# A change to a kernel

A Trainium2 kernel in Tile. Each change is traced through the code before it is run; then its result is given, and at the end why.

## The inputs

From the reference program:

~~~python
D_MODEL = 1024
BATCH = 1
SEQ = 256
DEPTH = 1
MIX_WIDTH = 256
CONV_K = 3
GMLP_GROUPS = 4
GMLP_CHUNK = 128
HEAD_DIM = 64
SB_HEADS = MIX_WIDTH // HEAD_DIM
FOX_HEADS = MIX_WIDTH // HEAD_DIM
Q_BLOCK = 128
N_BRANCH = 4
FFN_HIDDEN = -(-8 * D_MODEL // (3 * 256)) * 256
EPS = 1e-6
IN_SPLIT_SIZES = (MIX_WIDTH, MIX_WIDTH, MIX_WIDTH, 2 * MIX_WIDTH, MIX_WIDTH, MIX_WIDTH, MIX_WIDTH,
                  MIX_WIDTH, MIX_WIDTH, MIX_WIDTH, FOX_HEADS, N_BRANCH * D_MODEL)
N_IN = sum(IN_SPLIT_SIZES)
GRID_W = 64
CTX_LEN = 256
N_HEADS = 8
HEAD_DIM_2 = D_MODEL // 16
QK_W = N_HEADS * 2 * HEAD_DIM_2
V_W = N_HEADS * 2 * HEAD_DIM_2
ATTN_SCALE = HEAD_DIM_2 ** -0.5
ROT_FREQS = HEAD_DIM_2 // 4
ROPE_BASE = 10000.0
LAMBDA_STD = 0.1
F_GROUPS = 4
F_GROUP_DIM = D_MODEL // 8
F_W = F_GROUPS * F_GROUP_DIM
Q_OFF = 0
K_OFF = Q_OFF + QK_W
V_OFF = K_OFF + QK_W
F_OFF = V_OFF + V_W
GA_OFF = F_OFF + F_W
GF_OFF = GA_OFF + D_MODEL
PROJ_W = GF_OFF + D_MODEL
N_GROUPS = 4
def setup_inputs(seed=0):
    out = dict(first_inputs(seed))
    for name, value in second_inputs(seed + 1).items():
        if name != "x":
            out[name + "_2"] = value
    return out
def setup_inputs(seed=0):
    import zlib
    import numpy as np
    out = dict(_drawn_inputs(seed))
    spreads = {}
    factors = {'gmlp_ln_g': 5.027,
     'gmlp_ln_b': 8.0,
     'fox_q_norm_g': 7.164,
     'fox_k_norm_g': 6.886,
     'b_mod_2': 3.91,
     'norm1_g_2': 8.0,
     'norm2_g_2': 7.775,
     'lam_q1_2': 64.0,
     'lam_k1_2': 64.0,
     'lam_q2_2': 6.037,
     'lam_k2_2': 5.57,
     'subln_g_2': 8.0,
     'b_router_group_2': 8.0,
     'b_router_expert_2': 8.0,
     'final_g_2': 8.15}
    for name, (base, spread) in spreads.items():
        noise = np.random.default_rng([zlib.crc32(name.encode()), seed]).standard_normal(out[name].shape)
        drawn = base * np.exp(spread * noise) if base else spread * noise
        out[name] = __import__('jax').numpy.asarray(drawn.astype(out[name].dtype))
    for name, factor in factors.items():
        out[name] = (out[name] * factor).astype(out[name].dtype)
    return out
~~~

## The kernel

This version passes the check below. Parts that the changes do not touch are left out, as marked.

~~~python
import math
from contextlib import ExitStack
import numpy as np
import concourse.bass as bass
import concourse.tile as tile
from concourse import mybir
F32 = mybir.dt.float32
F32R = mybir.dt.float32r
BF = mybir.dt.bfloat16
I32 = mybir.dt.int32
AF = mybir.ActivationFunctionType
OP = mybir.AluOpType
AX = mybir.AxisListType
PSUM = bass.MemoryType.PSUM
EPS = 1e-6
D = 1024
# ... lines 17 to 23 stand in the diff
    parts = []
    parts.append(np.eye(128))
    parts.append((p[None, :] < p[:, None]).astype(np.float64))
    parts.append((p[:, None] <= p[None, :]).astype(np.float64))
    fm = float(np.finfo(np.float32).max)
    parts.append(np.where(p[None, :] <= p[:, None], fm, -fm))
    parts.append(np.broadcast_to(np.arange(CAP)[None, :], (128, CAP)))
    parts.append((p[:, None] < p[None, :]).astype(np.float64))
    ad = 2 * np.pi * ((p[:, None] * p[None, :]) % 128) / 128
    parts.append(np.concatenate([np.cos(ad), np.sin(ad)], 1) / math.sqrt(128))
    n = np.arange(256)
    an = 2 * np.pi * ((n[:, None] * n[None, :]) % 256) / 256
    cn = (np.cos(an) / 16.0).reshape(2, 128, 256).transpose(1, 0, 2).reshape(128, 512)
    sn = (-np.sin(an) / 16.0).reshape(2, 128, 256).transpose(1, 0, 2).reshape(128, 512)
    parts += [cn, sn]
    f32 = np.float32
    inv = (f32(1.0) / (f32(10000.0) ** (np.arange(16, dtype=f32) / f32(16)))).astype(f32)
# ... lines 41 to 46 left out
    parts.append(rp)
# ... lines 48 to 51 left out
def laid_out(v):
# ... lines 53 to 60 left out
    rows = [v[n] for n, _ in ROWS]
    return {"cols": np.ascontiguousarray(np.concatenate(cols, 1)),
            "rows": np.concatenate([np.asarray(r).reshape(-1) for r in rows])}
COLS = {"ident": (0, 128), "norm_mix_g": (128, 8), "norm_ffn_g": (136, 8), "norm1_g_2": (144, 8), "norm2_g_2": (152, 8),
# ... lines 65 to 70 left out
def body(tc, ins, consts, out, dbg=None, cap=CAP):
    nc = tc.nc
    ctx = ExitStack()
    E = ctx.enter_context
    g = {k: v for k, v in ins.items()}
    dbg = dbg or {}
    cst = E(tc.tile_pool(name="cst", bufs=1))
    raw = E(tc.tile_pool(name="raw", bufs=4))
    hl = E(tc.tile_pool(name="hl", bufs=4))
    pa = E(tc.tile_pool(name="pa", bufs=4, space=PSUM))
    px = E(tc.tile_pool(name="px", bufs=4, space=PSUM))
    def f32(ap):
        return ap.bitcast(F32)
    def A4():
        return pa.tile([128, 512], F32, name="acc")
    def X4(parts=128):
        return px.tile([128, 512], F32, name="aux")
# ... lines 88 to 90 left out
    mm = nc.tensor.matmul
# ... lines 92 to 95 left out
    def act(o, i, f=AF.Copy, **k):
        return nc.scalar.activation(o, i, f, **k)
    tt = nc.vector.tensor_tensor
    ts = nc.vector.tensor_scalar
    stt = nc.vector.scalar_tensor_tensor
    def split(src, hi, lo, scale=None):
        if scale is None:
            act(hi, src)
            tt(lo, src, f32(hi), op=OP.subtract)
        else:
            return act(hi, src, scale=scale), stt(lo, src, scale, f32(hi), op0=OP.mult, op1=OP.subtract)
    xt = cst.tile([128, 2, D], F32, name="xt")
    pk = cst.tile([128, COLS["wr"][0]], F32, name="pk")
    ck = cst.tile([128, COFF[C_DD] - 128], F32, name="ck")
    def cc_(i):
        return ck[:, COFF[i] - 128:COFF[i + 1] - 128]
    def pc(nm):
        return pk[:, COLS[nm][0]:COLS[nm][0] + COLS[nm][1]]
    with tc.high_priority(offset=4 * PRIO):
# ... lines 115 to 117 left out
    ident = pc("ident")
# ... lines 119 to 122 left out
    def col(nm, j):
        return pc(nm)[:, j:j + 1]
    mhalf = cst.tile([128, 32], F32, name="mhalf")
    nc.gpsimd.memset(mhalf, -0.5)
    ones = cst.tile([128, 128], F32, name="ones")
# ... lines 128 to 131 left out
    def rms_rstd(src, nm, junk):
        ss = cst.tile([128, 2], F32, name="ss" + nm)
        act(ta(junk, 0), ta(src, 0), AF.Square, accum_out=ss[:, 0:1])
        stt(ta(junk, 1), ta(src, 1), 1.0, ta(src, 1), op0=OP.mult, op1=OP.mult, accum_out=ss[:, 1:2])
        ms = cst.tile([128, 2], F32, name="ms" + nm)
        rs = cst.tile([128, 2], F32, name="rs" + nm)
        for c in ((slice(0, 1), slice(1, 2)) if nm == "m" else (slice(0, 2),)):
            ts(ms[:, c], ss[:, c], 1.0 / D, EPS, op0=OP.mult, op1=OP.add)
            first[0] = rsqrt(rs[:, c], ms[:, c])
        return rs
    def norm_T(src, nm, A, B, hi, lo, T=None, inplace=False):
        own = ExitStack()
        done = []
        if T is None:
            pool = own.enter_context(tc.tile_pool(name="nrm", bufs=1, reuse_waits="tile"))
            def T(name, shape, dt=F32, bufs=2):
                return pool.tile(shape, dt, name=name, bufs=bufs)
        if inplace:
            xn = src
            rs = rms_rstd(src, nm, [T("mw", [128, D]) for _ in range(2)])
        else:
            xn = [T("xn", [128, D]) for _ in range(2)]
            rs = rms_rstd(src, nm, xn)
        for t in range(2):
            ts(xn[t], ta(src, t), rs[:, t:t + 1], None, op0=OP.mult)
        for kt in range(8):
            p = X4()
            for t in range(2):
                nc.tensor.transpose(p[:, t * 128:t * 128 + 128], xn[t][:, kt * 128:kt * 128 + 128], ident)
            if B is None:
                done.append(split(p[:, :256], ka(hi, kt), ka(lo, kt), scale=A(kt)))
            else:
                y = T("yT", [128, 256], bufs=2)
                act(y, p[:, :256], AF.Identity, scale=A(kt), bias=B(kt))
                split(y, ka(hi, kt), ka(lo, kt))
        own.close()
        return done
    ring = [lambda: raw.tile([128, 2048], F32, name="raw")] * 4
    prio = [0]
    after = []
    class W:
        def __init__(self, rv, width):
            a = rv.shape[1]
            self.sa = max(1, 1024 // width)
# ... lines 176 to 185 stand in the diff
                            st.enter_context(tc.issue_after(x.ins))
                    act(h, rv[:, a0:a0 + n])
                    tt(l, rv[:, a0:a0 + n], f32(h), op=OP.subtract)
                self.h.append(h)
                self.l.append(l)
        def __call__(self, k, cs=slice(None)):
            i, r = divmod(k, self.sa)
            return self.h[i][:, r, cs], self.l[i][:, r, cs]
    def fetch(parts, width, r=None):
        a = parts[0][0].shape[1]
        with tc.high_priority(offset=prio[0]):
            if r is None:
                ring.append(ring.pop(0))
                r = ring[-1]()
            rv = r[:, :a * width].rearrange("p (a n) -> p a n", a=a)
            for ap, c0 in parts:
                nc.sync.dma_start(rv[:, :, c0:c0 + ap.shape[2]], ap)
        return rv
    def wload(parts, width, split_=True, rv=None):
        rv = fetch(parts, width) if rv is None else rv
        with tc.high_priority(offset=prio[0]):
            return W(rv, width) if split_ else rv
    def mm3(ps, L, R, start, stop):
        (lh, ll), (rh, rl) = L, R
        mm(ps, lh, rh, start=start, stop=False, skip_group_check=True)
        mm(ps, lh, rl, start=False, stop=False, skip_group_check=True)
        mm(ps, ll, rh, start=False, stop=stop, skip_group_check=True)
    def kview(ap):
        return ap.rearrange("(k p) n -> p k n", p=128)
# ... lines 215 to 220 left out
    def tok_steps(X, view, specs, width, nk=8, cut=None):
        xh, xl = X
        ps = [A4() for _ in range(2)]
        kt = 0
        per = cut or (2048 // width if width in (256, 512, 1024) else 4)
        while kt < nk:
            n = min(per, nk - kt)
            w_ = wload([(view[:, kt:kt + n, c0:c0 + w], o) for c0, w, o in specs], width)
            ks = [(k, t) for k in range(n) for t in range(2)]
            if kt + n == nk:
                ks.sort(key=lambda x: x[1])
            for i, (k, t) in enumerate(ks):
                s = slice(t * 128, t * 128 + 128)
                mm3(ps[t][:, :width], (ka(xh, kt + k)[:, s], ka(xl, kt + k)[:, s]), w_(k),
# ... lines 235 to 240 left out
    def feat_steps(X, view, c0, nk=8):
        xh, xl = X
        ps = [A4() for _ in range(2)]
        for kt in range(0, nk, 4):
            w_ = wload([(view[:, kt:kt + 4, c0:c0 + 512], 0)], 512)
            for k in range(4):
                for j in range(4):
                    js = slice(j * 128, j * 128 + 128)
                    mm3(ps[j // 2][:, (j % 2) * 256:(j % 2) * 256 + 256], w_(k, js),
# ... lines 250 to 264 left out
    ctmp = cst.tile([128, 2, 8], F32, name="ctmp")
    act(ctmp, csil, AF.Tanh, scale=0.5)
    stt(csil, ctmp, 1.0, csil, op0=OP.add, op1=OP.mult)
# ... lines 268 to 271 left out
    def mod_acc(ch, T):
# ... lines 273 to 280 left out
        for kt in range(0, 8, n):
            r = T("mw", [128, n, 512])
            nc.sync.dma_start(r, wm[:, kt:kt + n, ch * 512:ch * 512 + 512])
            for v in range(2 if ch < 4 else 1):
                ac = mods[ch, v]
                for k in range(kt, kt + n):
                    w, c = r[:, k - kt], csil[:, v, k:k + 1]
                    if k == 0:
                        act(ac, w, scale=c)
                    elif v:
                        pr = T("pr", [128, 512])
                        act(pr, w, scale=c)
                        nc.gpsimd.tensor_tensor(ac, ac, pr, op=OP.add)
                    else:
                        stt(ac, w, c, ac, op0=OP.mult, op1=OP.add)
    def mod_fin(ch, T):
        for v in range(2 if ch < 4 else 1):
            ac = mods.pop((ch, v))
# ... lines 299 to 304 left out
            if ch < 4 or 6 <= ch < 10:
                p = X4()
                for j in range(4):
                    nc.tensor.transpose(p[:, j * 128:j * 128 + 128], ac[:, j * 128:j * 128 + 128], ident)
                o = v * 48 + ch * 4
                md = T("md", [128, 4], bufs=2)
                nc.vector.tensor_reduce(md, p.rearrange("p (j k) -> p j k", j=4), axis=AX.X, op=OP.add)
                tt(modc[:, o:o + 4], modc[:, o:o + 4], md, op=OP.add)
    def acol(nm, o, dst):
        stt(dst, modc[:, o:o + 8], 1.0, pc(nm), op0=OP.add, op1=OP.mult)
    A1 = cst.tile([128, 8], F32, name="A1")
    AC = cst.tile([128, 8], F32, name="AC")
    A2c = cst.tile([128, 8], F32, name="A2c")
    def c1(t, j):
        return t[:, j:j + 1]
    xh = cst.tile([128, 8, S], F32R, name="xh")
    xl = cst.tile([128, 8, S], F32R, name="xl")
    X = (xh, xl)
    with tc.high_priority(offset=3 * PRIO):
        done = norm_T(xt, "m", lambda k: col("norm_mix_g", k), None, xh, xl)
    prio[0] = PRIO
# ... lines 326 to 333 stand in the diff
    with tc.issue_after(first[0].ins):
        nc.gpsimd.tensor_copy(trib, cc_(C_TRIS))
        nc.gpsimd.tensor_copy(identb, ident)
        nc.gpsimd.memset(oneb, 1.0)
    wv = kview(g["w_in"][0])
    w2v = kview(g["w_in_2"][0])
    cx_ = E(tc.tile_pool(name="cx", bufs=1))
    ch_ = cx_.tile([128, 8, S], F32R, name="ch")
    cl_ = cx_.tile([128, 8, S], F32R, name="cl")
    with tc.tile_pool(name="mix", bufs=1, reuse_waits="tile") as mx:
        def T(name, shape, dt=F32, bufs=1):
            n = int(np.prod(shape[1:])) * 4
            if 1536 < n <= 2080 and name not in ("ac", "pr"):
                return mx.tile(shape, dt, name=name, tag="m2", bufs=15)
            if name in ("ac", "mw", "ct", "pr"):
                return mx.tile(shape, dt, name=name, bufs=2)
            return mx.tile(shape, dt, name=name, bufs=bufs)
# ... lines 351 to 363 left out
        yT = [(T(f"yh{i}", [128, 2, S], F32R), T(f"yl{i}", [128, 2, S], F32R)) for i in range(4)]
        wcT = T("wcT", [128, 4, 128])
        p = X4()
        for i in range(4):
            nc.tensor.transpose(p[:, i * 128:i * 128 + 128], wsp[:, i], ident)
        tt(wcT, p.rearrange("p (g t) -> p g t", g=4), caus[:, None, :].to_broadcast([128, 4, 128]), op=OP.mult)
        ps = feat_proj(X, wv, 1280)
        sqT = T("sqT", [128, 2, S])
        skT = T("skT", [128, 2, S])
        act(sqT, ps[0].rearrange("p (j t) -> p j t", j=2))
        nc.vector.tensor_copy(skT, ps[1].rearrange("p (j t) -> p j t", j=2))
        ps = tok_proj(X, wv, [(1792, 512, 0)], 512)
# ... lines 376 to 380 left out
        def headsq(p, t, i):
            sq = T("hsq", [128, 256])
            act(sq, p, AF.Square)
            nc.vector.tensor_reduce(ssq[:, i, t], sq.rearrange("p (h d) -> p h d", h=4), axis=AX.X, op=OP.add)
# ... lines 385 to 389 left out
        def sb_scores(h):
            j, b = h // 2, (h % 2) * 64
            z = X4()
            mm(z[:, 0:128], sqT[b:b + 64, j, 0:128], skT[b:b + 64, j, 0:128], start=True, stop=True, skip_group_check=True)
            mm(z[:, 128:384], sqT[b:b + 64, j, 128:256], skT[b:b + 64, j, 0:256], start=False, stop=True, skip_group_check=True)
            be = T("sbw", [128, 384], bufs=2)
            act(be, z[:, :384], AF.Tanh, scale=0.0625)
# ... lines 397 to 409 left out
        def pvT(nm, h):
            w = W_[nm, h]
            p = X4()
            for i in range(3):
                nc.tensor.transpose(p[:, i * 128:i * 128 + 128], w[:, i * 128:i * 128 + 128], ident)
            wt = T("wT", [128, 384], bufs=2)
            act(wt, p[:, :384])
            wTs[nm, h] = wt
        def pv(nm, j, v, y):
            p = X4()
            for e in range(2):
                wt = wTs[nm, 2 * j + e]
                o = e * 256
                vs = slice(j * 128, j * 128 + 128)
                mm(p[:, o:o + 256], v[:, 0, vs], wt[:, 0:256], start=e == 0, stop=False, skip_group_check=True)
                mm(p[:, o + 128:o + 256], v[:, 1, vs], wt[:, 256:384], start=False, stop=True, skip_group_check=True)
            for e in range(2):
                b = e * 64
                split(p[b:b + 64, e * 256:e * 256 + 256], y[0][b:b + 64, j], y[1][b:b + 64, j])
        def four_heads(scores, nm, v, y, step):
# ... lines 430 to 432 left out
            for h in range(4):
                pvT(nm, h)
# ... lines 435 to 437 left out
                if h % 2:
                    pv(nm, h // 2, v, y)
        vv = T("vv", [128, 2, 256])
        fx = T("fx", [128, 2, 4])
        def fill_s():
            ps = yield from tok_steps(X, wv, [(1024, 256, 0), (2816, 4, 256)], 260)
# ... lines 444 to 447 left out
            ps = yield from tok_steps(X, wv, [(2304, 512, 0)], 512)
# ... lines 449 to 455 left out
        def gelu2(x_, o, shape):
            s = T("gs", shape, bufs=2)
# ... lines 458 to 460 left out
            act(s, s, AF.Tanh, scale=math.sqrt(2.0 / math.pi))
            stt(o, s, 1.0, x_, op0=OP.add, op1=OP.mult)
        def fill_f():
            ps = yield from feat_steps(X, wv, 0)
            act(cb, ps[0].rearrange("p (j t) -> p j t", j=2))
            act(cc, ps[1].rearrange("p (j t) -> p j t", j=2))
            ps = yield from feat_steps(X, wv, 512)
            tt(xc[:, :, 2:S + 2], cc, ps[0].rearrange("p (j t) -> p j t", j=2), op=OP.mult)
            gelu2(ps[1].rearrange("p (j t) -> p j t", j=2), u2, [128, 2, 256])
        cb = T("cb", [128, 2, S])
        cc = T("cc", [128, 2, S])
        xc = T("xc", [128, 2, S + 2])
        nc.gpsimd.memset(xc[:, :, 0:2], 0.0)
        u2 = T("u2", [128, 2, S])
# ... lines 475 to 477 left out
        stt(nab, fx, -1.0, fx, op0=OP.mult, op1=OP.min)
# ... lines 479 to 481 left out
        stt(lf, fx, 0.0, nab, op0=OP.min, op1=OP.subtract)
# ... lines 483 to 542 left out
        st = T("st", [128, 2, 8])
# ... lines 544 to 562 left out
        tt(cc, cc, cb, op=OP.mult)
# ... lines 564 to 588 left out
        def branch(n, gts, first):
            wb = g["w_branch"][0, n].rearrange("(k p) m -> p k m", p=128)
            w_ = wload([(wb, 0)], 1024)
            for q in range(4):
# ... lines 593 to 598 left out
                pv_ = p.rearrange("p (e t) -> p e t", e=2)
                gs = gts[q // 2][:, q % 2 * 2:q % 2 * 2 + 2]
# ... lines 601 to 628 left out
    post = E(tc.tile_pool(name="post", bufs=1, reuse_waits="tile"))
    G1, G2 = [post.tile([128, D], F32, name=n) for n in ("G1", "G2")]
    BA = post.tile([128, 2, D], F32, name="BA")
# ... lines 632 to 634 left out
    with hd2 as at:
        def T(name, shape, dt=F32, bufs=1):
            n = int(np.prod(shape[1:])) * 4
            if n > 4096:
                return at.tile(shape, dt, name=name, tag="t8", bufs=1)
            if n > 2048:
                return at.tile(shape, dt, name=name, tag="t4", bufs=8)
            if name[:2] == "vl":
                return at.tile(shape, dt, name=name, tag="vl", bufs=2)
            if n > 1024:
                return at.tile(shape, dt, name=name, tag="t2", bufs=6)
            return at.tile(shape, dt, name=name, bufs=bufs)
# ... lines 647 to 661 left out
        acc = [A4() for _ in range(4)]
        def ffn_in(c):
            gp, up = X4(), X4()
            for kt in range(0, 8, 4):
                w_ = wload([(fi[:, kt:kt + 4, c * 256:c * 256 + 256], 0),
# ... lines 667 to 672 left out
            th = T("th", [128, 512])
# ... lines 674 to 679 left out
        def ffn_out(c, H):
            hh, hlo = H
            w_ = wload([(fo[:, 2 * c:2 * c + 2, :], 0)], 1024)
            for k in range(2):
                for t in range(2):
                    ks = slice(k * 256 + t * 128, k * 256 + t * 128 + 128)
                    for n in range(2):
                        ns = slice(n * 512, n * 512 + 512)
# ... lines 688 to 708 left out
        stt(A2, A2, 1.0, g2b, op0=OP.add, op1=OP.mult)
# ... lines 710 to 735 left out
        def half(ps, w_, k0, feat):
            for k in range(k0, k0 + 4):
                for i in range(2):
                    r = slice(i * 128, i * 128 + 128)
                    if feat:
                        L, R = w_(k, r), (xh[:, k], xl[:, k])
                    else:
                        L, R = (xh[:, k, r], xl[:, k, r]), w_(k)
                    mm3(ps[:, i * 256:i * 256 + 256], L, R, k == 0 and i == 0, k == 7)
        def proj(c0, mid=None, feat=False):
            ps = A4()
            w_ = wload([(w2v[:, :, c0:c0 + 256], 0)], 256)
# ... lines 748 to 778 left out
        hdT = post.tile([128, 8, S], F32, name="hd")
# ... lines 780 to 794 left out
            qk = post.tile([128, 4, 512], F32R, name=("q0", "q1")[c % 2])
# ... lines 796 to 802 left out
            cxt = cx_.tile([128, 4, 512], F32R, name=("ch", "cl")[c % 2])
# ... lines 804 to 811 left out
        def heads(c, step):
            r = QKV[c]
            Q, C = r["Q"], r["C"]
# ... lines 815 to 818 left out
            def maps(n):
                j, t = divmod(n, 2)
                qs = slice(j * 256 + t * 128, j * 256 + t * 128 + 128)
                ks = slice(j * 256, j * 256 + 256)
# ... lines 823 to 828 left out
                st_ = T("sst", [128, 8], bufs=4)
# ... lines 830 to 839 left out
            def turned(n):
# ... lines 841 to 846 left out
                o = slice(t * 128, t * 128 + 128)
                split(p.rearrange("p (k q) -> p k q", k=4), aT[j][0][:, :, o], aT[j][1][:, :, o])
            def attended(j):
                if j == 0:
                    hv.append(A4())
                p = hv[0]
                for k in range(4):
                    v = V[k // 2]
                    cs = slice(k % 2 * 256 + j * 128, k % 2 * 256 + j * 128 + 128)
                    mm3(p[:, j * 256:j * 256 + 256], (v[0][:, cs], v[1][:, cs]), (aT[j][0][:, k], aT[j][1][:, k]), j == 0 and k == 0, k == 3)
            hv = []
            for w in ORDER[c > 0].split():
# ... lines 859 to 870 left out
            for n in range(4):
                mm(p[:, n:n + 1], sq[:, n * 128:n * 128 + 128], ones[:, 0:1], start=n == 0, stop=True, skip_group_check=True)
# ... lines 873 to 880 left out
            for n in range(4):
                mm(p[:, n * 128:n * 128 + 128], hs[:, 8 + n:9 + n].to_broadcast([128, 128]), ident, start=n == 0, stop=True, skip_group_check=True)
            stt(o, o, sg, p, op0=OP.mult, op1=OP.mult)
        def chain(*gs):
            for x in gs:
                yield from x
        fills = [chain(qkv(1), four(0)), chain(qkv(2), four(1)), chain(qkv(3), gates(gf, 4608, 0)), chain(*[gates(gf, 4608, i) for i in range(1, 4)])]
        for _ in qkv(0):
            pass
        for c in range(4):
            heads(c, lambda: next(fills[c], None))
            for _ in fills[c]:
                pass
        fT = fT[0]
        ring += [lambda n=n: cx_.tile([128, 2048], F32R, name=n).bitcast(F32) for n in ("ch", "cl")]
        ring += [lambda n=n: post.tile([128, 2048], F32R, name=n).bitcast(F32) for n in ("q0", "q1")]
        fth = T("fth", [128, 4, S], F32R)
        ftl = T("ftl", [128, 4, S], F32R)
        cn = cb_(C_CN).rearrange("p (k n) -> p k n", k=2)
        sn = cb_(C_SN).rearrange("p (k n) -> p k n", k=2)
        for gg in range(4):
            y12 = T("y12", [128, 2, 256])
            p = X4()
            for t in range(2):
                mm(p[:, t * 256:t * 256 + 256], fT[:, gg, t * 128:t * 128 + 128], cb_(C_DD), start=t == 0, stop=True, skip_group_check=True)
            act(y12, p.rearrange("p (t c) -> p t c", t=2))
            p = X4()
            for k in range(2):
                mm(p[:, 0:256], y12[:, k, 0:128], cn[:, k], start=k == 0, stop=False, skip_group_check=True)
                mm(p[:, 0:256], y12[:, k, 128:256], sn[:, k], start=False, stop=k == 1, skip_group_check=True)
            split(p[:, 0:256], fth[:, gg], ftl[:, gg])
        wa = kview(g["w_attn_out_2"][0])
        wf = kview(g["w_four_out_2"][0])
        for c in range(2):
            ps = feat_proj((fth, ftl), wf, c * 512, nk=4)
            for i in range(2):
                gs = gf[c][:, 2 * i:2 * i + 2]
                stt(gs, gs, 1.0, ps[i].rearrange("p (j t) -> p j t", j=2), op0=OP.add, op1=OP.mult)
        for _ in chain(*[gates(ga, 3584, i) for i in range(4)]):
            pass
        for h in range(8):
            split(hdT[:, h], xh[:, h], xl[:, h])
        ring.append(lambda: post.tile([128, 2048], F32, name="hd"))
        show("attnT", f32(xh))
        show("fourT", f32(fth))
        yh = [T("yh", [128, 4, S], F32R) for _ in range(2)]
        yl = [T("yl", [128, 4, S], F32R) for _ in range(2)]
        for c in range(2):
            ps = feat_proj(X, wa, c * 512)
            for i in range(2):
                s2 = slice(2 * i, 2 * i + 2)
                g1_, g2_ = ga[c][:, s2], gf[c][:, s2]
                stt(g1_, g1_, 1.0, ps[i].rearrange("p (j t) -> p j t", j=2), op0=OP.add, op1=OP.mult)
                tt(g1_, g1_, g2_, op=OP.add)
                split(g1_, yh[c][:, s2], yl[c][:, s2], scale=0.5)
        wo2 = kview(g["w_out_2"][0])
        router_weights()
        xa = [T("xa", [128, D]) for _ in range(2)]
        cuts = (512, 256, 256)
        ss = cst.tile([128, len(cuts), 2], F32, name="ss2")
        pl = X4()
        def residual(c, c0, t, p):
            cs = slice(c0, c0 + cuts[c])
            m_ = T("mo", [128, 512])[:, :cuts[c]]
            tt(m_, p, G1[:, cs], op=OP.mult)
            tt(xt[:, t, cs], xt[:, t, cs], m_, op=OP.add)
            act(m_, xt[:, t, cs], AF.Square, accum_out=ss[:, c, t:t + 1])
        def logits(c, c0, t):
            n = cuts[c]
            p = X4()
            for k in range(n // 128):
                nc.tensor.transpose(p[:, k * 128:k * 128 + 128], xt[:, t, c0 + k * 128:c0 + k * 128 + 128], ident)
            x_ = T("xT", [128, 512])
            act(x_[:, :n], p[:, :n])
            for k in range(n // 128):
                kt = c0 // 128 + k
                mm(pl[:, t * 20:t * 20 + 20], x_[:, k * 128:k * 128 + 128], wr[:, kt], start=kt == 0 and t == 0, stop=kt == 7, skip_group_check=True)
            cs = slice(c0, c0 + n)
            tt(xa[t][:, cs], xt[:, t, cs], A2[:, cs], op=OP.mult)
        c0, late = 0, None
        for c, n in enumerate(cuts):
            last = c == len(cuts) - 1
            ps = tok_proj((yh, yl), wo2, [(c0, n, 0)], n, mid=late, cut=8 if last else 4)
            with tc.high_priority(offset=2 * PRIO if last else 0):
                for t in range(2):
                    residual(c, c0, t, ps[t][:, :n])
                    if last:
# ... lines 968 to 971 left out
        def stay_warm(t, n=256):
            mm(scrap[0:2, 0:n], t, G2[:, 0:n], start=True, stop=True, skip_group_check=True)
        with tc.high_priority(offset=2 * PRIO):
            ms = cst.tile([128, 2], F32, name="ms2")
            rs = cst.tile([128, 2], F32, name="rs2")
            rt = cst.tile([128, 2, 20], F32, name="rt")
            xnh = xh.rearrange("p (t k) s -> p t (k s)", t=2)
            xnl = xl.rearrange("p (t k) s -> p t (k s)", t=2)
            for t in range(2):
                c = slice(t, t + 1)
                nc.vector.tensor_reduce(ms[:, c], ss[:, :, t], axis=AX.X, op=OP.add)
                ts(ms[:, c], ms[:, c], 1.0 / D, EPS, op0=OP.mult, op1=OP.add)
                rsqrt(rs[:, c], ms[:, c])
                stt(rt[:, t], pl[:, t * 20:t * 20 + 20], rs[:, c], brow, op0=OP.mult, op1=OP.add)
                stay_warm(rt[:, t, 0:2])
                stt(xa[t], xa[t], rs[:, c], B2, op0=OP.mult, op1=OP.add)
                stay_warm(xa[t][:, 0:2])
                rounded = act(xnh[:, t], xa[t])
                tt(xnl[:, t], xa[t], f32(xnh[:, t]), op=OP.subtract)
                stay_warm(f32(xnl[:, t, 0:2]))
    show("x1", xt)
    NE, EH = 16, 512
    with tc.tile_pool(name="moe", bufs=1, reuse_waits="tile") as mo:
        def T(name, shape, dt=F32, bufs=1, tag=""):
            return mo.tile(shape, dt, name=name, bufs=bufs, tag=tag)
# ... lines 997 to 1002 stand in the diff
        def first_max(l, n, nm, op, out=None):
            m = T(nm + "m", [128, 2])
            nc.vector.reduce_max(m, l, axis=AX.X)
            stay_warm(m)
            c = T(nm + "c", [128, 2, n])
            for t in range(2):
                stt(c[:, t], l[:, t], m[:, t:t + 1], kio[:, 0:n], op0=OP.is_equal, op1=OP.mult)
            ix = T(nm + "i", [128, 2])
            nc.vector.reduce_max(ix, c, axis=AX.X)
            if nm != "r2":
                stay_warm(ix)
            tt(c, c, ix[:, :, None].to_broadcast([128, 2, n]), op=op)
            return m, c
        mg_, N = first_max(lg, 4, "rg", OP.is_lt)
        lem = T("lem", [128, 2, 4, 4])
        stt(lem, N[:, :, :, None].to_broadcast([128, 2, 4, 4]), -1e30, le.rearrange("p t (g e) -> p t g e", g=4), op0=OP.mult, op1=OP.add)
# ... lines 1019 to 1022 left out
        nc.vector.reduce_sum(wg, eg, axis=AX.X)
# ... lines 1024 to 1026 left out
        stt(lemf, O1, -3e30, lemf, op0=OP.mult, op1=OP.add)
        m2, O2 = first_max(lemf, 16, "r2", OP.is_equal)
        selb = T("selb", [128, 2, 16], BF)
        tt(selb, O1, O2, op=OP.add)
        sel = T("sel", [128, 2, 16])
        tt(sel, O1, O2, op=OP.add)
# ... lines 1033 to 1035 left out
        act(T("sw", [128, 2]), w12[:, 0], AF.Silu)
# ... lines 1037 to 1040 left out
        gate = cst.tile([128, 2, 16], F32, name="gate")
        tt(gate, O1, w12[:, 1][:, :, None].to_broadcast([128, 2, 16]), op=OP.mult)
        tt(O2, O2, w12[:, 2][:, :, None].to_broadcast([128, 2, 16]), op=OP.mult)
        tt(gate, gate, O2, op=OP.add)
        show("gate", gate)
        g3 = T("g3", [128, 2, 16, 3], BF)
        gr = T("gr", [128, 2, 16])
        nc.vector.tensor_copy(g3[:, :, :, 0], gate)
        tt(gr, gate, g3[:, :, :, 0], op=OP.subtract)
        nc.vector.tensor_copy(g3[:, :, :, 1], gr)
        tt(gr, gr, g3[:, :, :, 1], op=OP.subtract)
        nc.vector.tensor_copy(g3[:, :, :, 2], gr)
        p = X4()
        mm(p[:, 0:16], trib, selb[:, 0], start=True, stop=True, skip_group_check=True)
        mm(p[:, 16:32], oneb, selb[:, 0], start=False, stop=False, skip_group_check=True)
        mm(p[:, 16:32], trib, selb[:, 1], start=False, stop=True, skip_group_check=True)
        mm(p[:, 32:48], oneb, selb[:, 0], start=False, stop=False, skip_group_check=True)
        mm(p[:, 32:48], oneb, selb[:, 1], start=False, stop=True, skip_group_check=True)
        rk = cst.tile([128, 2, 16], F32, name="rk")
        stt(rk, p[:, 0:32].rearrange("p (t e) -> p t e", t=2), 1.0, sel, op0=OP.add, op1=OP.mult)
        ts(rk, rk, -1.0, None, op0=OP.add)
        cnt = T("cnt", [128, 1])
        nc.vector.reduce_max(cnt, p[:, 32:48], axis=AX.X)
        cnti = cst.tile([128, 1], I32, name="cnti")
        nc.vector.tensor_copy(cnti, cnt)
        if cap < CAP:
            ov = T("ov", [128, 2, 16])
            ts(ov, rk, float(cap), 1000.0, op0=OP.is_ge, op1=OP.mult)
            tt(rk, rk, ov, op=OP.add)
# ... lines 1070 to 1208 stand in the diff
        def rstd(t):
            for n, x_, o, _ in halves(t):
                act(o, x_, AF.Square, accum_out=fs[:, t, n:n + 1])
            tt(fs[:, t, 2:3], fs[:, t, 0:1], fs[:, t, 1:2], op=OP.add)
            ts(fs[:, t, 2:3], fs[:, t, 2:3], 1.0 / D, EPS, op0=OP.mult, op1=OP.add)
            rsqrt(fs[:, t, 3:4], fs[:, t, 2:3])
        def normed():
            r0, r1 = fs[:, 0, 3:4], fs[:, 1, 3:4]
            for n, x_, o, f_ in halves(0):
                stt(o, x_, r0, f_, op0=OP.mult, op1=OP.mult)
            (_, xa_, oa, fa), (_, xb, ob, fb) = halves(1)
            tt(ob, xb, fb, op=OP.mult)
            act(ob, ob, scale=r1)
            stt(oa, xa_, r1, fa, op0=OP.mult, op1=OP.mult)
        for t in range(2):
            for n in range(2):
                cs = slice(n * 512, n * 512 + 512)
                tt(xt[:, t, cs], xt[:, t, cs], acc[2 * t + n], op=OP.add)
# ... lines 1227 to 1238 stand in the diff
                p = X4()
                for t in range(2):
                    nc.tensor.transpose(p[:, t * 128:t * 128 + 128], xf[:, t, kt * 128:kt * 128 + 128], ident)
                act(yT_[:, kt], p[:, :256])
            for e in range(NE):
                w1 = kview(g["w_exp_gate_2"][0, e])
                w3 = kview(g["w_exp_up_2"][0, e])
                w2 = kview(g["w_exp_down_2"][0, e])
                GU = []
                for w in (w1, w3):
                    ps = [A4(), A4()]
                    for kt in range(0, 8, 4):
                        wt = wload([(w[:, kt:kt + 4], 0)], 512, split_=False)
                        for k in range(4):
                            for j in range(4):
# ... lines 1254 to 1260 stand in the diff
                    stt(hv, hv, 1.0, GU[0][i], op0=OP.add, op1=OP.mult)
                    stt(hv, hv, 0.5, GU[1][i], op0=OP.mult, op1=OP.mult)
                Y = [X4() for _ in range(4)]
                for kt in range(0, 4, 2):
                    wt = wload([(w2[:, kt:kt + 2], 0)], 1024, split_=False)
                    for k in range(2):
                        for t in range(2):
                            for n in range(2):
                                mm(Y[2 * t + n], hd_[:, kt + k, t * 128:t * 128 + 128], wt[:, k, n * 512:n * 512 + 512],
                                   start=kt + k == 0, stop=kt + k == 3, skip_group_check=True)
                for t in range(2):
                    for n in range(2):
                        cs = slice(n * 512, n * 512 + 512)
                        m_ = T("mo3", [128, 512], bufs=2, tag="yeh")
                        stt(m_, Y[2 * t + n], go[:, t, e:e + 1], G2[:, cs], op0=OP.mult, op1=OP.mult)
                        tt(xt[:, t, cs], xt[:, t, cs], m_, op=OP.add)
            for t in range(2):
                rstd(t)
            normed()
        for t in range(2):
            for n in (range(2) if t == 0 else (1, 0)):
                cs = slice(n * 512, n * 512 + 512)
                (nc.sync, nc.scalar)[n].dma_start(out[0, t * 128:t * 128 + 128, cs], oo[:, t, cs])
    ctx.close()
_INS = ["x", "norm_mix_g", "w_in", "w_conv", "w_spatial", "b_spatial", "gmlp_ln_g", "gmlp_ln_b", "fox_q_norm_g",
# ... lines 1286 to 1288 left out
        "w_router_expert_2", "b_router_expert_2", "w_exp_gate_2", "w_exp_up_2", "w_exp_down_2", "final_g_2"]
def kernel(**inputs):
# ... lines 1291 to 1303 left out
    out = nc.dram_tensor("out_0_dram", (1, S, D), F32, kind="ExternalOutput").ap()
# ... lines 1305 to 1308 left out
~~~

## The check

Each version is built for the chip and then run in the instruction-level simulator with its race detector on. The run must end, and the outputs must be finite and agree with the reference within bounds. A version can fail by a data race, a semaphore race, a deadlock, NaN or inf, wrong values, a read of memory that it has not written, or a refusal by the build. The simulator fills memory that was never written with NaN and refuses most reads of bytes that still belong to an earlier tile. Tile gives a tile its slot at its first write; tiles of one tag take their slots in the order in which the code first writes them, while other ready work may be reordered; a deadlock over slots is found when the kernel is built.

## Change 1, to the kernel above

~~~diff
--- before.py
+++ after.py
@@ -17,7 +17,6 @@
 S = 256
 CAP = 64
 PRIO = 1200
-NSPLIT = {}
 C_IDENT, C_STRICT, C_CAUS, C_MIN, C_IOTA, C_TRIS, C_DD, C_CN, C_SN, C_ROPE = range(10)
 def host_consts():
     p = np.arange(128)
@@ -176,10 +175,9 @@
             self.h, self.l = [], []
             for i, a0 in enumerate(range(0, a, self.sa)):
                 n = min(self.sa, a - a0)
-                h = hl.tile([128, 1024], F32R, name="wh")
-                l = hl.tile([128, 1024], F32R, name="wl")
-                h = h[:, :n * width].rearrange("p (a n) -> p a n", a=n)
-                l = l[:, :n * width].rearrange("p (a n) -> p a n", a=n)
+                w = hl.tile([128, 2048], F32R, name="w")
+                h = w[:, :n * width].rearrange("p (a n) -> p a n", a=n)
+                l = w[:, 1024:1024 + n * width].rearrange("p (a n) -> p a n", a=n)
                 with ExitStack() as st:
                     if after:
                         for x in after.pop(0):
@@ -326,8 +324,6 @@
     after += [done[0],done[0],done[3]]
     with tc.high_priority(offset=PRIO):
         nc.sync.dma_start(ck, consts[:, 128:COFF[C_DD]])
-    twice = cst.tile([128, CAP], F32, name="twice")
-    tt(twice, ident[:, 0:CAP], ident[:, CAP:128], op=OP.add)
     kio = cst.tile([128, 16], F32, name="kio")
     ts(kio, cc_(C_IOTA)[:, 0:16], -1.0, 32.0, op0=OP.mult, op1=OP.add)
     trib, oneb, identb = [cst.tile([128, 128], BF, name=n) for n in ("trib", "oneb", "identb")]
@@ -997,6 +993,7 @@
         urgent = tc.high_priority(offset=2 * PRIO)
         urgent.__enter__()
         ring.append(lambda: post.tile([128, 2048], F32, name="BA"))
+        ring.extend([lambda: hl.tile([128, 2048], F32R, name="w").bitcast(F32)] * 4)
         show("rt", rt)
         lg, le = rt[:, :, 0:4], rt[:, :, 4:20]
         iota = cc_(C_IOTA)
@@ -1070,139 +1067,122 @@
         urgent.__exit__(None, None, None)
         def gather(q):
             es = slice(4 * q, 4 * q + 4)
-            slb = T("slb", [128, 2, 4, 2, CAP], BF)
+            slb = T("slb", [128, 2, 4, CAP], BF)
             sl = T("sl", [128, 2, 4, CAP], F32R)
             def places(o, t):
                 return tt(o, iota[:, None, :].to_broadcast([128, 4, CAP]), rk[:, t, es][:, :, None].to_broadcast([128, 4, CAP]), op=OP.is_equal)
             if q == 0:
-                chosen = [places(sl[:, t], t) for t in range(2)]
-            for t in range(2):
-                for a in range(2):
-                    placed = places(slb[:, t, :, a], t)
+                for t in range(2):
+                    places(sl[:, t], t)
+            for t in range(2):
+                places(slb[:, t], t)
                 if q:
-                    act(sl[:, t], slb[:, t, :, 0])
-                    chosen = [placed]
-            xg = [T("xg", [128, 8, 2, 2, CAP], F32R, bufs=3) for _ in range(2)]
-            for kt in range(8):
+                    act(sl[:, t], slb[:, t])
+            xg = T("xg", [128, 8, 4 * CAP], bufs=2)
+            for kt in range(0, 8, 2):
                 p = X4()
-                for a, part in enumerate((xnh, xnl)):
-                    for t in range(2):
-                        mm(p[:, a * 256:a * 256 + 256], part[:, t, kt * 128:kt * 128 + 128], sl[:, t].rearrange("p e s -> p (e s)"),
-                           start=a == 0 and t == 0, stop=t == 1, skip_group_check=True)
-                pv_ = p.rearrange("p (a f e s) -> p f e a s", a=2, f=2, e=2)
-                copied = act(xg[0][:, kt], pv_[:, 0])
-                copied = copied, (nc.vector.tensor_copy if q and kt % 2 else act)(xg[1][:, kt], pv_[:, 1])
-            return [xg, None, None, copied, chosen + [placed], slb]
+                for k in range(2):
+                    ks = slice((kt + k) * 128, (kt + k) * 128 + 128)
+                    for i, (part, t) in enumerate(((xnh, 0), (xnh, 1), (xnl, 0), (xnl, 1))):
+                        mm(p[:, k * 256:k * 256 + 256], part[:, t, ks], sl[:, t].rearrange("p e s -> p (e s)"),
+                           start=k == 0 and i == 0, stop=i == 3, skip_group_check=True)
+                (nc.vector.tensor_copy if kt % 4 else act)(xg[:, kt:kt + 2], p.rearrange("p (k c) -> p k c", k=2))
+            return xg, slb
         def back(q, slb):
-            st_ = T("slT", [128, 4, S], F32R, bufs=2)
-            for e in range(0, 4, 2):
-                p = px.tile([128, 512], BF, name="aux")
-                for f in range(2):
-                    for t in range(2):
-                        o = f * 256 + t * 128
-                        nc.tensor.transpose(p[:, o:o + 128], slb[:, t, e + f].rearrange("p a s -> p (a s)"), identb)
-                act(st_[:, e:e + 2], p.rearrange("p (f t) -> p f t", f=2))
+            st_ = T("slT", [128, 2, S], F32R, bufs=2)
+            p = px.tile([128, 512], BF, name="aux")
+            for f in range(2):
+                for t in range(2):
+                    o = f * 256 + t * 128
+                    nc.tensor.transpose(p[:, o:o + 128], slb[:, t, 2 * f:2 * f + 2].rearrange("p e s -> p (e s)"), identb)
+            act(st_, p.rearrange("p (f t) -> p f t", f=2))
             p = X4()
-            for e in range(4):
+            for f in range(2):
+                e = 4 * q + 2 * f
                 for t in range(2):
-                    mm(p[:, 3 * e:3 * e + 3], slb[:, t, e].rearrange("p a s -> p (a s)"), g3[:, t, 4 * q + e], start=e == 0 and t == 0, stop=t == 1, skip_group_check=True)
-            gsl = T("gsl", [128, 4], bufs=2)
-            nc.vector.reduce_sum(gsl, p[:, 0:12].rearrange("p (e c) -> p e c", c=3), axis=AX.X)
+                    mm(p[:, 6 * f:6 * f + 6], slb[:, t, 2 * f:2 * f + 2].rearrange("p e s -> p (e s)"),
+                       g3[:, t, e:e + 2].rearrange("p e c -> p (e c)"), start=f == 0 and t == 0, stop=t == 1, skip_group_check=True)
+            gsl = T("gsl", [128, 2], bufs=2)
+            pv_ = p[:, 0:12].rearrange("p (f e c) -> p f e c", f=2, e=2)
+            for e in range(2):
+                b = slice(64 * e, 64 * e + 64)
+                nc.vector.reduce_sum(gsl[b], pv_[b, :, e], axis=AX.X)
             return st_, gsl
-        def gate_up(e, Q, after=None):
+        def gate_up(i, xg):
             GU = []
-            for i, nm in enumerate(("w_exp_gate_2", "w_exp_up_2")):
-                w = kview(g[nm][0, e])
+            for nm in ("w_exp_gate_2", "w_exp_up_2"):
                 p = X4()
+                GU.append(p)
                 for kt in range(0, 8, 4):
-                    with ExitStack() as st:
-                        for x in after[2 * i + kt // 4] if after else ():
-                            st.enter_context(tc.issue_after(x.ins))
-                        w_ = wload([(w[:, kt:kt + 4], 0)], 512, rv=early.pop((e, i, kt), None))
-                    for k in range(4):
-                        L = Q[0][e % 4 // 2][:, kt + k, e % 2].rearrange("p a s -> p (a s)")
-                        wh, wl = w_(k)
-                        mm(p, L, wh, start=kt + k == 0, stop=False)
-                        mm(p, L, wl, start=False, stop=kt + k == 7)
-                if i == 0:
-                    s_ = T("gus", [128, 512])
-                    act(s_[0:64], p[64:128])
-                    act(s_[64:128], p[0:64])
-                    tt(s_, s_, p, op=OP.add)
-                    act(s_, s_, AF.Silu)
+                    ws = [wload([(kview(g[nm][0, 2 * i + e])[:, kt:kt + 4], 0)], 512, split_=False) for e in range(2)]
+                    for k in range(kt, kt + 4):
+                        for e in range(2):
+                            c = (i % 2 * 2 + e) * CAP
+                            mm(p[64 * e:64 * e + 64], xg[:, k, c:c + CAP], ws[e][:, k - kt], start=k == 0, stop=k == 7, skip_group_check=True)
+                if len(GU) == 1:
+                    s_ = T("gus", [128, 512], bufs=2)
+                    act(s_, p, AF.Silu)
             th = T("eth", [128, 512], bufs=2)
             tt(th, s_, p, op=OP.mult)
             return th
-        def down(e, th, Q):
-            w2 = kview(g["w_exp_down_2"][0, e])
+        def down(i, th, way):
+            st_, gsl = way
             p = X4()
             for k in range(4):
-                mm(p[:, k * 64:k * 64 + 64], th[:, k * 128:k * 128 + 128], twice, start=k == 0, stop=True, skip_group_check=True)
-            ns_ = NSPLIT.get(e, 1)
-            hT = []
-            for i in range(ns_):
-                hT.append(T("hT", [128, 2, 2, CAP], F32R, bufs=3))
-                split(p[:, i * 128:i * 128 + 128].rearrange("p (k s) -> p k s", k=2), hT[i][:, :, 0], hT[i][:, :, 1])
-            hN = [None] * 2
-            for i in range(ns_, 2):
-                hN[i] = T("hN", [128, 2, CAP], bufs=3)
-                act(hN[i], p[:, i * 128:i * 128 + 128].rearrange("p (k s) -> p k s", k=2))
+                nc.tensor.transpose(p[:, k * 128:k * 128 + 128], th[:, k * 128:k * 128 + 128], ident)
+            hT = T("hT", [128, 4, 2, CAP], bufs=2)
+            act(hT, p.rearrange("p (k e s) -> p k e s", k=4, e=2))
             Y = [X4(), X4()]
-            R = slice(0, 128 if ns_ else 64)
-            ws = [wload([(w2[:, 2 * i:2 * i + 2], 0)], 1024, split_=i < ns_) for i in range(2)]
-            kn = [(k, n) for k in (0, 2, 3, 1) for n in range(2)]
-            if e == NE - 1:
-                kn.sort(key=lambda x: x[1])
-            for k, n in kn:
-                ns = slice(n * 512, n * 512 + 512)
-                i, k2 = divmod(k, 2)
-                if i < ns_:
-                    L = hT[i][:, k2].rearrange("p a s -> p (a s)")
-                    wh, wl = ws[i](k2, ns)
-                    mm(Y[n], L, wh, start=k == 0, stop=False, skip_group_check=True)
-                    mm(Y[n], L, wl, start=False, stop=k == 1, skip_group_check=True)
-                else:
-                    mm(Y[n][:64], hN[i][:, k2], ws[i][:, k2, ns], start=k == 0, stop=k == 1, skip_group_check=True)
+            last = i == NP - 1
+            w2 = [kview(g["w_exp_down_2"][0, 2 * i + e]) for e in range(2)]
+            for k0 in range(0, 4, 2):
+                ws = [wload([(w2[e][:, k0:k0 + 2], 0)], 1024, split_=False) for e in range(2)]
+                kn = [(k, n) for k in range(k0, k0 + 2) for n in range(2)]
+                if last and k0:
+                    kn.sort(key=lambda x: x[1])
+                for k, n in kn:
+                    for e in range(2):
+                        mm(Y[n][64 * e:64 * e + 64], hT[:, k, e], ws[e][:, k - k0, n * 512:n * 512 + 512], start=k == 0, stop=k == 3, skip_group_check=True)
+            gs = gsl[:, i % 2:i % 2 + 1]
             for n in range(2):
                 yh_ = T("yeh", [128, 512], F32R, bufs=2)
                 yl_ = T("yel", [128, 512], F32R, bufs=2)
-                gs = Q[2][R, e % 4:e % 4 + 1]
-                if e < NE - 1:
-                    split(Y[n][R], yh_[R], yl_[R], scale=gs)
+                if not last:
+                    split(Y[n], yh_, yl_, scale=gs)
                 else:
                     yg = T("yg", [128, 512], bufs=2, tag="eth")
-                    stt(yg[R], Y[n][R], gs, G2[R, n * 512:n * 512 + 512], op0=OP.mult, op1=OP.mult)
-                    split(yg[R], yh_[R], yl_[R])
+                    stt(yg, Y[n], gs, G2[:, n * 512:n * 512 + 512], op0=OP.mult, op1=OP.mult)
+                    split(yg, yh_, yl_)
                 for t in range(2):
-                    L = Q[1][R, e % 4, t * 128:t * 128 + 128]
-                    mm(acc[2 * t + n], L, yh_[R], start=e in (0, NE - 1), stop=False)
-                    mm(acc[2 * t + n], L, yl_[R], start=False, stop=e >= NE - 2)
-        KEY = (1, 1, 4)
-        early = {KEY: fetch([(kview(g[("w_exp_gate_2", "w_exp_up_2")[KEY[1]]][0, KEY[0]])[:, KEY[2]:KEY[2] + 4], 0)], 512,
-                            T("early", [128, 2048], bufs=3, tag="xg"))}
-        Qs = {0: gather(0)}
-        th = gate_up(0, Qs[0], ((), (Qs[0][4][1], rounded), (Qs[0][4][2], Qs[0][3][1]), (Qs[0][4][2], Qs[0][3][1])))
-        Qs[0][1:3] = back(0, Qs[0][5])
+                    L = st_[:, i % 2, t * 128:t * 128 + 128]
+                    mm(acc[2 * t + n], L, yh_, start=i in (0, NP - 1), stop=False)
+                    mm(acc[2 * t + n], L, yl_, start=False, stop=i >= NP - 2)
+        NP = NE // 2
+        ring.append(lambda: T("xr8", [128, 2048]))
+        xgs, slots = {}, {}
+        xgs[0], slots[0] = gather(0)
+        th = gate_up(0, xgs[0])
+        ways = {0: back(0, slots[0])}
         acc = [A4() for _ in range(4)]
-        for e in range(NE):
-            if e % 4 == 2 and e + 2 < NE:
-                with tc.issue_after(Qs[e // 4][3][1].ins):
-                    Q = Qs[e // 4 + 1] = gather(e // 4 + 1)
-                    Q[1:3] = back(e // 4 + 1, Q[5])
-            th2 = gate_up(e + 1, Qs[(e + 1) // 4]) if e + 1 < NE else None
-            if e == NE - 1:
+        for i in range(NP):
+            if i % 2 == 0 and i + 2 < NP:
+                q = i // 2 + 1
+                xgs[q], slots[q] = gather(q)
+                ways[q] = back(q, slots[q])
+            th2 = gate_up(i + 1, xgs[(i + 1) // 2]) if i + 1 < NP else None
+            if i == NP - 1:
                 for t in range(2):
                     for n in range(2):
                         cs = slice(n * 512, n * 512 + 512)
-                        m_ = T("mo2", [128, 512], tag="gus")
+                        m_ = T("mo2", [128, 512], bufs=2, tag="gus")
                         tt(m_, acc[2 * t + n], G2[:, cs], op=OP.mult)
                         tt(xt[:, t, cs], xt[:, t, cs], m_, op=OP.add)
                 acc = [A4() for _ in range(4)]
-            down(e, th, Qs[e // 4])
+            down(i, th, ways[i // 2])
             th = th2
         fg = post.tile([128, D], F32, name="G1")
         nc.sync.dma_start(fg, bc_rows(g["final_g_2"], D))
-        oo = T("oo", [128, 2, D], bufs=3, tag="xg")
+        oo = T("oo", [128, 2, D], bufs=2, tag="xg")
         fs = cst.tile([128, 2, 4], F32, name="fs")
         def halves(t):
             return [(n, xt[:, t, n * 512:n * 512 + 512], oo[:, t, n * 512:n * 512 + 512], fg[:, n * 512:n * 512 + 512]) for n in range(2)]
@@ -1227,12 +1207,13 @@
             rstd(t)
         normed()
         cv = nc.values_load(cnti[0:1, 0:1], min_val=0, max_val=256)
+        ring[:] = [lambda: raw.tile([128, 2048], F32, name="raw")] * 4
         with tc.If(cv > cap):
             go = T("go", [128, 2, 16])
             ts(go, rk, float(cap), None, op0=OP.is_ge)
             tt(go, go, gate, op=OP.mult)
-            xf = T("xf", [128, 2, D], bufs=3, tag="xg")
-            yT_ = T("yTo", [128, 8, S], bufs=3, tag="xg")
+            xf = T("xf", [128, 2, D], bufs=2, tag="xg")
+            yT_ = T("yTo", [128, 8, S], tag="xr8")
             for t in range(2):
                 tt(xf[:, t], f32(xnh[:, t]), f32(xnl[:, t]), op=OP.add)
             for kt in range(8):
@@ -1254,7 +1235,7 @@
                                 mm(ps[j // 2][:, (j % 2) * 256:(j % 2) * 256 + 256], wt[:, k, j * 128:j * 128 + 128], yT_[:, kt + k],
                                    start=kt + k == 0 and j % 2 == 0, stop=kt + k == 7, skip_group_check=True)
                     GU.append(ps)
-                hd_ = T("hdo", [128, 4, S], bufs=2, tag="slT")
+                hd_ = T("hdo", [128, 4, S])
                 for i in range(2):
                     hv = hd_[:, 2 * i:2 * i + 2].rearrange("p a t -> p (a t)")
                     act(hv, GU[0][i], AF.Tanh, scale=0.5)
~~~

### Trace

1. The hunks in order.
- `NSPLIT` goes.
- In `W`, two `hl` tiles `wh`/`wl` of 4096 bytes become one tile `w` of 8192 bytes, split in halves.
- `twice` goes.
- `ring` gains four `hl` tiles `w`, later one `xr8`.
- `slb`, `xg`, `slT`, `gsl`, `hT` change shape, and `hN` and `early` go.
- Experts run in pairs, with partitions 0-63 for the even one and 64-127 for the odd one.
- Tag `xg` drops to 2 bufs and `gus` rises to 2.
- `ring` is reset before the `If`.
- `yTo` moves to tag `xr8`, and `hdo` gets its own tag.

2. `W`: do the halves collide? `h = w[:, :n * width]` and `l = w[:, 1024:1024 + n * width]`. Width 260 gives sa = 3, so at most 780 columns. Widths 256, 512 and 1024 give 1024. The halves are disjoint and `tt` still reads `f32(h)` after `act`. Four slots hold as many pairs as before, so the number in flight is unchanged.

3. Ring. `fetch` rotates `ring.append(ring.pop(0))`. In the experts there are 4 `raw`, `ch`, `cl`, `q0`, `q1`, `hd`, `BA`, 4 `w` and `xr8`, 15 entries of 8192 bytes. Every expert `wload` has `split_=False`, so no `W` competes for `w` there. At most two loads are awaited together before their matmuls. The earliest one's readers are all earlier instructions, so the slot waits point backwards. The lambda's `T` resolves at call time to the `moe` version, whose pool is open through the `If`. `ch` to `q1` and `w` are bitcast to F32, so the operands are plain fp32.

4. `gather`. For q=0, `places(sl[:, t], t)` for t=0,1, then `slb`; for q>0, `act(sl[:, t], slb[:, t])` follows the places of that t. Both t of both tiles are written before reading. At kt=0: k=0, i=0 starts the bank, and columns 0-255 take four terms (hi and lo parts for two token halves). k=1, i=0 has `start=False` on columns 256-511. Are those bits stale? The Trainium skill's PSUM page says a first matmul clears the whole 2 KiB bank over the quadrants written, so the first write there overwrites. kt=2 copies by vector, kt=4 by scalar, kt=6 by vector; `xg[:, 6:8]` ends the 8 rows. Tile is 8*256*4 = 8192 bytes.

5. `back`. f=0,1 and t=0,1 transpose 128 columns (e s) of bf16 into a bf16 tile at 0, 128, 256, 384, in aligned even runs. `st_` receives [128, 2, 256], with partition 64e+s. The gate product: columns 6f..6f+5 from `g3[:, t, e:e+2]`, contiguous since `g3` is [128,2,16,3]. f=1 starts on clear bits. A slot of expert e needs columns of its own e: `pv_[b, :, e]` with b = 64e..64e+63 picks those, and sums c into [64, 2]. Both halves of `gsl` are written before `gs` reads 128 rows. `slb`, bufs 1, is rewritten by the next gather only after `back` has read it in code order.

6. `gate_up`. Pair 0: c = 0 and 64; pair 3: i % 2 = 1, c = 128 and 192 in `xgs[1]`, experts 6 and 7; pair 7: `xgs[3]`, experts 14 and 15, matching `4*q`. Does the second `start` at k=0 erase the first expert's partial? e=0 writes partitions 0-63, e=1 64-127: different quadrants, and clearing is per bank and quadrant. Are the column tiles legal? Output start 64 is permitted, and both use all 128 rows, so they are one row group and not different row tiles. The operands are fp32, not float32r, so the forced column group is not involved. k=7 stops both. `act(s_, p, AF.Silu)` then reads 128 written partitions; `th` is gate times up.

7. `down`. Four fp32 transposes of `th` fill the bank; `hT` is [128,4,2,64], column 64e+s. `w2` pieces hold k0, k0+1 by 1024. k=0 starts, k=3 stops; for the last pair the sort affects only k0=2, with k=2 before k=3 kept for each n by the stable sort. `Y` is complete on 128 partitions. Empty slots have zero one-hot columns, so `xg`, hence `Y`, are finite zeros.

8. Accumulators. i=0 starts; i=6 (`NP - 2`) stops; at i=7 the old `acc` is read into `xt` through G2, new tiles are taken, and i=7 has `start` on the hi term and `stop` on the lo. `yg` carries G2 already, and the later add uses `acc` directly. All eight pairs are counted once.

9. Slots. `xg`: gather(1) at i=0 takes the second; gather(2) at i=2 needs `xgs[0]`, last read by gate_up(1) at i=0; gather(3) at i=4 needs `xgs[1]`, last read by gate_up(3) at i=2. `oo` takes group 2's slot after gate_up(5), `xf` group 3's after gate_up(7). `slT` and `gsl`, bufs 2: ways[2] is written at i=2 while ways[0] ended with down(1); ways[3] at i=4 after down(3). `eth`: `yg` for n=0 takes th(6)'s slot, n=1 takes th(7)'s after its transposes. `gus` and `mo2` agree on 2 bufs. `px`: gate, up, transpose, Y0, Y1 on 4 banks; each waits only on an evacuation of a tile finished earlier in code, so no cycle appears.

10. The `If`. `ring[:]` leaves only `raw`, so no load takes `xr8` while `yTo` lives there; both are 8192 bytes, bufs 1. `hdo` is 4096 bytes with writes before reads in printed lines. `mo3` stays on `yeh`.

11. Space. In `moe`: slb -1024, xg -8192, slT -4096, gus +2048, hT +1024, hN -1536, xr8 +8192, hdo +4096, total +512; `twice` gives back 256; `hl` is equal at 32768. Growth is about 256 bytes before small `gsl` differences. The full total cannot be formed from the printed lines, so this is left as a small residual risk.

12. Removed names: `early`, `Qs`, `twice`, `NSPLIT` have no printed reader left; `rounded` is merely unused. The `issue_after` edges removed were ordering hints; data dependencies remain on the tiles. Whether an omitted line names `NSPLIT` is not visible.

13. Weighing: no certain fault was met. The riskiest new access is the second expert's matmul group at `p[64 * e:64 * e + 64]` sharing a bank; its own quadrants, selected by that slice, close it. The space growth is the main remaining doubt. The forecast is that the version passes.

Verdict before the run: it passes the check (chance of passing: 80 in 100).

### Result

The version passed the check. It also gave the right result on a Trainium2 chip.

## Why change 1 passed

A near version deadlocked:

~~~text
DeadlockException: Deadlock detected!
Tile xr8_9466 (needed by I-9467, InstDMACopy from kernel.py::200) is waiting for a slot of tag 'xr8' (without tag= or offset=, a tile's tag is its name) of pool 'moe' (bufs=1); all of that tag's slots are held by yTo_9272.
Tile q0_9785 (needed by I-9786, InstDMACopy from kernel.py::200) is waiting for a slot of tag 'q0' (without tag= or offset=, a tile's tag is its name) of pool 'post' (bufs=1); all of that tag's slots are held by q0_9484.
[cut]
~~~

From that version to this one:

~~~diff
--- before.py
+++ after.py
@@ -1208,4 +1208,5 @@
         normed()
         cv = nc.values_load(cnti[0:1, 0:1], min_val=0, max_val=256)
+        ring[:] = [lambda: raw.tile([128, 2048], F32, name="raw")] * 4
         with tc.If(cv > cap):
             go = T("go", [128, 2, 16])
~~~

The place that could most easily have broken is the fallback block. This change adds `ring.append(lambda: T("xr8", [128, 2048]))` and puts `yT_ = T("yTo", [128, 8, S], tag="xr8")` on the same one-slot tag. `yT_` is written before the expert loop and is read by the gate and up matmuls of all 16 experts, so its slot is not free until the last of them.

Each expert there makes 6 loads (2 gate, 2 up, 2 down). A 15-entry ring would therefore reach `xr8` by the third expert. That load would wait for `yTo`, whose later readers come after the matmuls that need the load.

`ring[:] = [lambda: raw.tile([128, 2048], F32, name="raw")] * 4`, placed before `tc.If(cv > cap)`, leaves only `raw` tiles. Their readers are matmuls earlier in the code.

The near version differs by that line alone, and its message names the pair: `xr8_9466`, needed by the DMA `I-9467`, waits for the slot held by `yTo_9272`. The wait of `q0_9785` on `q0_9484` is likely a consequence, since the ring goes on past the stuck load.

The deciding rule, that a tile waits until its tag's slot is released, comes from the message. The near version gave no program. This version passed the simulator and, separately, was right on the chip.

The trace in hindsight. Step 10 decided it: `ring[:]` leaves only `raw`, "so no load takes `xr8` while `yTo` lives there". Step 13 ranked the shared bank in `gate_up` as the riskiest access, but the near run shows the ring was the closer danger. Recounted: 15 ring entries, +512 bytes in `moe`, +256 after `twice`, and slot reuse through `gather(3)` all hold. The open doubts, the space total of step 11 and the unseen lines that might name `NSPLIT` in step 12, are settled by the build succeeding. The column halves of step 6 are supported by the simulator pass and, separately, by the right result on the chip.

To carry over. When a rotating list of load buffers gains a tile whose one-slot tag is also given to a long-lived tile, check that the list is cut back before that tile's loop begins, including in a conditional block that reuses the same loader.
